# A change to a kernel

A Trainium2 kernel in raw Bass. Each change is traced through the code before it is run; then its result is given, and at the end why.

## The inputs

From the reference program:

~~~python
D_MODEL = 1024
BATCH = 1
SEQ = 256
DEPTH = 2
DEC_BATCH = 1
DEC_SEQ = 64
PAST_LEN = 512
CHUNK = 64
QBLOCK = 128
HEAD_DIM = 64
GROUP_WIDTH = D_MODEL // 4
N_GH = GROUP_WIDTH // HEAD_DIM
RMS_EPS = 1e-6
ROPE_THETA = 10000.0
LRU_WIDTH = GROUP_WIDTH
LRU_BLOCKS = N_GH
LRU_BLOCK = LRU_WIDTH // LRU_BLOCKS
CONV_W = 4
LRU_C = 8.0
MLA_HEADS = N_GH
MLA_Q_RANK = GROUP_WIDTH
MLA_KV_RANK = GROUP_WIDTH // 2
MLA_NOPE = HEAD_DIM
MLA_ROPE = HEAD_DIM // 2
MLA_V = HEAD_DIM
RET_HEADS = N_GH
RET_DK = HEAD_DIM
RET_DV = HEAD_DIM
MLSTM_HEADS = N_GH
MLSTM_DK = HEAD_DIM
MLSTM_DV = HEAD_DIM
FFN_HIDDEN = -(-8 * D_MODEL // (3 * 256)) * 256
IN_SIZES = (LRU_WIDTH, LRU_WIDTH,
            MLA_Q_RANK, MLA_KV_RANK, MLA_ROPE,
            RET_HEADS * RET_DK, RET_HEADS * RET_DK, RET_HEADS * RET_DV, RET_HEADS * RET_DV,
            MLSTM_HEADS * MLSTM_DK, MLSTM_HEADS * MLSTM_DK, MLSTM_HEADS * MLSTM_DV, MLSTM_HEADS * MLSTM_DV,
            2 * MLSTM_HEADS)
~~~

The reference program's inputs, by name, type and shape:

~~~text
x_prompt: float32 [1, 256, 1024]
x_sample: float32 [1, 64, 1024]
cache_mla_ckv: float32 [2, 1, 512, 128]
cache_mla_krope: float32 [2, 1, 512, 32]
state_lru_h: float32 [2, 1, 256]
state_lru_conv: float32 [2, 1, 3, 256]
state_ret: float32 [2, 1, 4, 64, 64]
state_mlstm_C: float32 [2, 1, 4, 64, 64]
state_mlstm_n: float32 [2, 1, 4, 64]
state_mlstm_m: float32 [2, 1, 4]
norm_mix: float32 [2, 1024]
w_in: float32 [2, 1024, 2984]
lru_conv_w: float32 [2, 4, 256]
lru_conv_b: float32 [2, 256]
lru_wa: float32 [2, 4, 64, 64]
lru_ba: float32 [2, 256]
lru_wx: float32 [2, 4, 64, 64]
lru_bx: float32 [2, 256]
lru_lambda: float32 [2, 256]
mla_q_norm: float32 [2, 256]
mla_wq_b: float32 [2, 256, 384]
mla_qn_norm: float32 [2, 64]
mla_qr_norm: float32 [2, 32]
mla_kv_norm: float32 [2, 128]
mla_kr_norm: float32 [2, 32]
mla_wkv_b: float32 [2, 128, 512]
mla_kn_norm: float32 [2, 64]
mlstm_b_if: float32 [2, 8]
out_norm: float32 [2, 1024]
w_out: float32 [2, 1024, 1024]
norm_ffn: float32 [2, 1024]
w_gu: float32 [2, 1024, 5632]
w_down: float32 [2, 2816, 1024]
~~~

## The kernel

This version passes the check below. Parts that the changes do not touch are left out, as marked.

~~~python
from contextlib import ExitStack
import numpy as np
import concourse.bass as bass
from concourse import mybir
ALU = mybir.AluOpType
ACT = mybir.ActivationFunctionType
AX = mybir.AxisListType
F32 = mybir.dt.float32
P = 128
D = 1024
KT = D // P
SEQ, DEC, PAST = 256, 64, 512
DEPTH = 2
T = SEQ + DEC
TP = 384
NT = TP // P
G = 256
H, HD = 4, 64
# ... lines 19 to 21 left out
QD = HD + ROPE
# ... lines 23 to 25 left out
AW = SEQ + DEC + CONV - 1
# ... lines 27 to 33 left out
LG = [float(np.log(1.0 - 2.0 ** (-5.0 - h))) for h in range(H)]
# ... lines 35 to 43 left out
HT = T // 2
# ... lines 45 to 50 left out
MSLOTS = 3
SCORE_PARTS = ((0, 384), (448, 64))
WARM = 12
def constants():
    parts, at, n = [], {}, 0
# ... lines 56 to 59 left out
        at[name] = (n, a.shape[1])
# ... lines 61 to 79 left out
    lg = np.log(1.0 - 2.0 ** (-5.0 - np.arange(H)))
# ... lines 81 to 99 left out
def layer_uses():
# ... lines 101 to 114 left out
    for h in range(H):
        u += [(f"ds{h}", (2 + h % 2,)), (f"do{h}", (6 + h % 2,))]
    d("rq0", "rq1", "rk0", "rk1")
    fill = [(), ("rvt0", "rvt1"), ("lx1",), ()]
    u += [("bk0", (4, 5)), ("rva", (0,)), ("bq0", (6,)), ("rvb", (1,)), ("bs0", (2, 3)), ("rvc", (7,))]
    for h in range(H):
# ... lines 121 to 131 left out
                u += [("lx0", (6,))]
        else:
# ... lines 134 to 143 stand in the diff
        u += [(f"fa{j}", (3 * (j % 2),)), (f"fb{j}", (3 * (j % 2) + 1,)), (f"fc{j}", (3 * (j % 2) + 2,))]
    for q in range(NQ):
        u += [(f"ya{q}", (3 * (q % 2),)), (f"yb{q}", (3 * (q % 2) + 1,)), (f"yc{q}", (3 * (q % 2) + 2,))]
    return u
def weight_chunks():
    c = [("ql", "w_in", C_QL, 256), ("kvr", "w_in", C_KV, 168), ("mo", "w_in", C_MO, 256),
         ("mv", "w_in", C_MV, 256), ("mq", "w_in", C_MQ, 256), ("mk", "w_in", C_MK, 256),
         ("rq", "w_in", C_RQ, 256), ("rk", "w_in", C_RK, 256), ("rv", "w_in", C_RV, 256),
         ("lx", "w_in", C_LX, 256), ("rg", "w_in", C_RG, 256), ("lg", "w_in", C_LG, 256)]
# ... lines 153 to 159 left out
LAST_USE = {"kvr": "kvr", "ql": "ql1", "mo": "moc", "mv": "mvc", "mq": "mqc", "mk": "mkc", "rq": "rq1",
            "rk": "rk1", "rg": "rgc", "rv": "rvc", "lx": "lx1", "lg": "lg1"}
# ... lines 162 to 164 left out
def build(nc, I, O):
    with ExitStack() as ctx:
        def sb(name, shape):
            return ctx.enter_context(nc.sbuf_tensor(name, shape, F32))
        sems = {}
        def sem(name):
            if name not in sems:
                sems[name] = ctx.enter_context(nc.semaphore(name))
            return sems[name]
        ring = sb("ring", [P, SLOTS, SLOT])
        cst = sb("cst", [P, NCONST])
        _, cat = constants()
        def C(name, rows=P):
            a, n = cat[name]
            return cst[0:rows, a:a + n]
        ident = C("ident")
        xT = sb("xT", [P, KT, T])
        hT = sb("hT", [P, KT, TP])
        mixT = sb("mixT", [P, KT, T])
        rstd = sb("rstd", [P, T])
        cols = sb("cols", [P, NROWS])
        bcn = sb("bcn", [P, DEPTH, KVR + 2 * ROPE])
        gq = sb("gq", [P, DEPTH])
        c8 = sb("c8", [P, DEPTH * 2])
        c16 = sb("c16", [P, DEPTH * 2])
        lamt = sb("lamt", [P, 4, DEPTH * 2])
        wqb = sb("wqb", [P, 2, H * QD])
        wkvb = sb("wkvb", [P, H * 2 * HD])
        wa = sb("wa", [P, DEPTH, 2, P])
        wx = sb("wx", [P, DEPTH, 2, P])
        pckv = sb("pckv", [P, 4, KVR])
        pkr = sb("pkr", [P, DEPTH, 4, ROPE])
# ... lines 197 to 203 stand in the diff
        AR = 10624
        arena = sb("arena", [P, AR])
        def view(base, n, **kw):
            assert base + n <= AR, (base, n)
            return arena[:, base:base + n]
# ... lines 209 to 242 left out
        lg = take(2 * AW).rearrange("p (k n) -> p k n", k=2)
# ... lines 244 to 252 left out
        WORK = 10770
        work = sb("work", [P, WORK])
# ... lines 255 to 264 left out
        raw = part(4, T)
        raws = [raw[:, n, :] for n in range(4)]
        ktm = part(NT, G)
        vaug = part(NT, H, HD + 1)
        gate = part(2, T)
# ... lines 270 to 273 left out
        wt = part(2, 576)
        vw = part(2, NT, HD + 1)
        qg = part(H, P)
        ytm_at = wk
        ytm = part(NT, H, HD)
        ybm = part(NT, H, HD)
# ... lines 280 to 283 left out
        xgm = mixT
        hp = mixT[:, :, :].rearrange("p k n -> p (k n)").rearrange("p (s k n) -> p s k n", s=4, k=4)
        pair_sums = [x.rearrange("p (s k n) -> p s k n", s=3, k=4) for x in
                     (work[:, dmx_at:dmx_at + 1536], work[:, ytm_at:ytm_at + 1536])]
        pr_sum = pr[:, 0:512].rearrange("p (k n) -> p k n", k=4)
        wqb_sum = wqb[:, :, :].rearrange("p k n -> p (k n)")[:, 0:512].rearrange("p (k n) -> p k n", k=4)
        def sums_of(name):
# ... lines 291 to 294 left out
            at = pair_sums[{"mo": 0, "mv": 1, "mq": 0, "mk": 1}[name]]
            return at[:, 0], at[:, 1], at[:, 2]
        hp4 = ktm[:, :, :].rearrange("p t n -> p (t n)")[:, 0:4 * HT].rearrange("p (k n) -> p k n", k=4)
        pair_t = sb("pair_t", [P, 4 * HT])
        pair_p1, pair_u2, pair_u34 = pair_t[:, 0:HT], pair_t[:, HT:T], pair_t[:, T:2 * T]
        pair_out = {"mo": gate[:, :, :].rearrange("p k n -> p (k n)"), "mq": raw[:, 0:2, :].rearrange("p k n -> p (k n)"),
                    "mk": raw[:, 2:4, :].rearrange("p k n -> p (k n)"), "rg": gate[:, :, :].rearrange("p k n -> p (k n)")}
        wt_pair = work[:, wt_at:wt_at + 1152]
        dhf = dh[:, :, :].rearrange("p a n -> p (a n)")
        ysq = dhf[:, 0:NT * G].rearrange("p (t h e) -> p t h e", t=NT, h=H)
        pastT = ybm[:, :, :, :].rearrange("p t h e -> p (t h e)")[:, 256:768]
# ... lines 306 to 312 stand in the diff
        mift = sb("mift", [P, NT, 64])
        bro = raw[0:H, 3, :]
        mro = sb("mro", [H, T])
        r1 = sb("r1", [H, TP])
        r2 = sb("r2", [H, T])
        r3 = sb("r3", [H, DEC + H])
        nm = sb("nm", [H, TP])
        ctm = sb("ctm", [P, NT, H])
        em = sb("em", [P, NT, H])
        glb = sb("glb", [P, H + 2 * DEC])
        ps = ctx.enter_context(nc.psum_tensor("ps", [P, 8, 512], F32))
        flat = ps[:, :, :].rearrange("p b n -> p (b n)")
        def col(name, i, rows_=P):
            return cols[0:rows_, ROWS[name] + i:ROWS[name] + i + 1]
        uses = layer_uses()
        banks = dict(uses)
# ... lines 329 to 334 left out
        before = {}
# ... lines 336 to 342 left out
        def wait_filled(eng, use, l):
            k = banks[use][0]
            eng.wait_ge(filled[k], l * nfill[k] + order[use])
        def claim(pe, use, l):
            for prev in before[use]:
                if prev is not None:
                    k = banks[prev][0]
                    pe.wait_ge(read[k], l * nfill[k] + order[prev])
                elif l > 0:
                    for k in {banks[last[b_]][0] for b_ in banks[use]}:
                        pe.wait_ge(read[k], l * nfill[k])
                else:
                    top = max(banks[use])
                    pe.wait_ge(sem("x_turned"), top + 1)
                    if 0 in banks[use]:
                        pe.wait_ge(sem("cols_ready"), 1)
        def bank(use, a, n, rows_=P):
            base = banks[use][0] * 512
            return flat[0:rows_, base + a:base + a + n]
        made = {}
        per = {}
        def need(eng, name, l, n, k=None):
            assert per.setdefault(name, n) == n, name
            eng.wait_ge(sem(name), l * n + (n if k is None else k))
        def stepper(eng, chain):
            def step(ins, name=None, bank_read=None):
                if bank_read is not None:
                    use, l = bank_read
                    k = banks[use][0]
                    ins.then_inc(read[k], 1)
                    eng.wait_ge(read[k], l * nfill[k] + order[use])
                    return
                k = name or chain
                made[k] = made.get(k, 0) + 1
                ins.then_inc(sem(k), 1)
                eng.wait_ge(sem(k), made[k])
            return step
        def now_read(eng, use):
            eng.sem_inc(read[banks[use][0]], 1)
# ... lines 382 to 394 left out
        SMALL = []
        r = ROWS
        def row(name, n, src, at=0):
            SMALL.append((rows[r[name]:r[name] + n, at:at + src.shape[-1]], src))
        row("norm_mix", DEPTH * KT, I["norm_mix"].rearrange("l (k p) -> (l k) p", p=P))
        row("norm_ffn", DEPTH * KT, I["norm_ffn"].rearrange("l (k p) -> (l k) p", p=P))
        row("out_norm", DEPTH * KT, I["out_norm"].rearrange("l (k p) -> (l k) p", p=P))
# ... lines 402 to 412 left out
        row("b_f", DEPTH, I["mlstm_b_if"][:, H:2 * H], at=32)
        GAINS, ROWLOADS, SMALL, CIN = SMALL[0], SMALL[1:], [], []
        SMALL.append((bcn[:, :, 0:KVR], I["mla_kv_norm"].partition_broadcast(P)))
        SMALL.append((bcn[:, :, KVR:KVR + ROPE], I["mla_kr_norm"].partition_broadcast(P)))
        SMALL.append((bcn[:, :, KVR + ROPE:], I["mla_qr_norm"].partition_broadcast(P)))
        SMALL.append((m0[:, :], I["state_mlstm_m"].rearrange("l b h -> (b h) l")))
        for l in range(DEPTH):
# ... lines 420 to 426 stand in the diff
            wav = I["lru_wa"][l].rearrange("(t a) i j -> a i t j", a=2)
            wxv = I["lru_wx"][l].rearrange("(t a) i j -> a i t j", a=2)
            for a in range(2):
                rs = slice(a * HD, (a + 1) * HD)
                SMALL.append((s0c[rs, l], s0v[a]))
                CIN.append((cin[rs, l, :, a, :], cv[a]))
                SMALL.append((ct[rs, l, a::2, HD], nv[a]))
                SMALL.append((wa[rs, l, :, rs], wav[a]))
                SMALL.append((wx[rs, l, :, rs], wxv[a]))
        NTABLES = 16 * (len(SMALL[5::2]) + 1)
        @block.sync
        def _(sp):
            for e in range(2):
                half = slice(e * D // 2, (e + 1) * D // 2)
                sp.dma_start(xtm[:, 1, half], I["x_prompt"][0, P:2 * P, half]).then_inc(sem(f"x_loaded{e}"), 16)
                sp.dma_start(xtm[0:DEC, 2, half], I["x_sample"][0, :, half]).then_inc(sem(f"x_loaded{e}"), 16)
# ... lines 443 to 488 left out
            for n, (a, e) in enumerate(((0, 512), (512, 768), (896, 1024), (768, 896))):
                sp.wait_ge(sem("y_out") if n < 3 else sem("y_last"), n + 2 if n < 3 else 1)
                sp.dma_start(O["yp"][0, :, a:e].rearrange("(t p) c -> p t c", p=P), yout[:, 0:2, a:e]).then_inc(
                    sem("y_written"), 16)
                if n < 2:
                    sp.wait_ge(sem("y_out_s"), n + 1)
                    sp.dma_start(O["ys"][0, :, a:e], yout[0:DEC, 2, a:e]).then_inc(sem("y_written"), 16)
# ... lines 496 to 510 left out
        def _(pool):
# ... lines 512 to 525 left out
            def pair_weights(l, i):
# ... lines 527 to 539 left out
                elif name == "rg":
                    need(pool, "y_d", l, 1)
                    wait_filled(pool, f"do{H - 1}", l)
# ... lines 543 to 550 left out
                step(tt(s4, a12, s2, ALU.subtract), "mixed")
            def mix_weights(l, i):
                name = MIX_CHUNKS[i]
# ... lines 554 to 560 stand in the diff
                    need(pool, "h_sums", l, 4)
                wait_chunk(pool, name, l)
# ... lines 563 to 568 left out
            for n, t in enumerate((rows[:, :], cin[:, :, :, :, :], ct[:, :, :, :], wa[:, :, :, :], wx[:, :, :, :])):
                nc.gpsimd.memset(t, 0.0).then_inc(sem("cleared_small"), 1)
            nout = [0]
            def out(dst, src):
                nout[0] += 1
                pool.dma_start(dst, src, allow_slow_non_contiguous=True).then_inc(sem("out_done"), 16)
# ... lines 575 to 582 left out
            for l in range(DEPTH):
# ... lines 584 to 619 left out
                both, first = slice(QD, QD + 2), slice(QD, QD + 1)
# ... lines 621 to 627 left out
                def rotate(n):
# ... lines 629 to 634 left out
                    step(nc.gpsimd.tensor_tensor(t2, t2, C("sin_f"), ALU.mult))
                    step(nc.gpsimd.tensor_tensor(raws[n], raws[n], C("cos_f"), ALU.mult))
# ... lines 637 to 643 left out
                for grp in "dc":
                    if grp == "c":
                        if l == 0:
                            pool.wait_ge(sem("tables_loaded"), NTABLES)
                        pair_weights(l, PAIRS.index("rg"))
                        need(pool, "decay_d", l, H)
# ... lines 650 to 665 stand in the diff
                for s, (pre, e) in enumerate((("p", SEQ), ("s", 323))):
                    for k in range(2):
                        out(O[pre + "_lru_conv"][l, 0, :, k * P:(k + 1) * P].rearrange("j p -> p j"),
                            xpad[:, k, e:e + 3])
                need(pool, "lru_scanned", l, 1)
                for s, (pre, e) in enumerate((("p", SEQ - 1), ("s", AW - 1))):
                    for k in range(2):
                        out(O[pre + "_lru_h"][l, :, k * P:(k + 1) * P].rearrange("b p -> p b"),
# ... lines 674 to 681 left out
                if l + 1 < DEPTH:
                    wait_filled(pool, f"yc{NQ - 1}", l)
                    for t, val in ((qh[HD:P, 0::2, :], 0.0), (qh[0:HD, 1::2, :], 0.0), (kf[:, :, T:TP], 0.0),
                                   (wt[:, :, T:576], 0.0), (qg[:, :, DEC:P], 0.0), (vaug[:, :, :, HD:HD + 1], 1.0)):
# ... lines 686 to 688 left out
        def _(pe):
            mm = nc.tensor.matmul
            def fill(ins, use):
                ins.then_inc(filled[banks[use][0]], 1)
# ... lines 693 to 726 left out
            def feature(use, l, name, c, m, right=hT, ks=range(KT)):
                if ks[0] == 0:
                    claim(pe, use, l)
                    wait_chunk(pe, name, l)
                w = chunk(name, l, 256)
                for k in ks:
                    if right is not hT:
                        if l == 0 and k < KT // 2:
                            pe.wait_ge(sem("cols_ready"), k + 2)
                        else:
                            pe.wait_ge(sem("mix_gained"), l * KT // 2 + k + 1 - (0 if l else KT // 2))
                    ins = mm(bank(use, 0, T, m), w[:, k, c:c + m], right[:, k, 0:T], start=(k == 0), stop=(k == KT - 1))
                if ks[-1] == KT - 1:
                    fill(ins, use)
            def pair_product(name, l, p, opens=False, closes=False):
                w, _ = quarters(name, l)
                s2, s3, s4 = sums_of(name)
                x, at = {1: ("a", 0), 2: ("a", 2), 6: ("a", 1), 5: ("b", 0), 7: ("b", 1), 3: ("c", 0), 4: ("c", 1)}[p]
# ... lines 745 to 749 left out
                for k in range(KT // 2):
                    left = {1: w[:, k, 0, 0, :], 2: w[:, k, 1, 0, :], 3: s4[:, k, :], 4: w[:, k, 1, 1, :],
                            5: w[:, k, 0, 1, :], 6: s2[:, k, :], 7: s3[:, k, :]}[p]
                    right = {1: hT[:, 2 * k, 0:HT], 2: hT[:, 2 * k + 1, 0:HT], 3: hT[:, 2 * k + 1, HT:T],
                             4: hp[:, 3, k, :] if name != "rg" else hp4[:, k, :],
                             5: hp[:, 0, k, :], 6: hp[:, 2, k, :], 7: hp[:, 1, k, :]}[p]
                    ins = mm(bank(use, at * HT, HT), left, right, start=(opens and k == 0), stop=(k == KT // 2 - 1),
                             skip_group_check=True)
                if closes:
                    fill(ins, use)
            def feature_pair(name, l):
# ... lines 761 to 763 left out
                a, b_, c = f"{name}a", f"{name}b", f"{name}c"
# ... lines 765 to 809 left out
            def value_tiles(which, l, p):
# ... lines 811 to 815 left out
                for t in range(NT):
                    ins = nc.tensor.transpose(bank(u, t * P, P), wt[:, p, t * P:(t + 1) * P], ident)
# ... lines 818 to 825 left out
            def causal_scores(use, l, h):
                claim(pe, use, l)
                q, k = qh[:, h, :], kf[:, h // 2, :]
# ... lines 829 to 835 stand in the diff
                o = lambda t: bank(use, t * e, e)
                mm(o(0), w[:, 0:128], vaug[:, 0, h, 0:e], start=True, stop=True)
                mm(o(1), w[:, 128:256], vaug[:, 0, h, 0:e], start=True, stop=False)
                mm(o(1), w[:, 256:384], vaug[:, 1, h, 0:e], start=False, stop=True)
                mm(o(2), w[:, 448:576], vaug[:, 2, h, 0:e], start=True, stop=False)
                mm(o(2), cross, state, start=False, stop=True)
# ... lines 842 to 851 stand in the diff
                for p in range(2):
                    for t in range(NT):
                        ins = nc.tensor.transpose(
                            bank(use, p * 512 + t * P, P),
                            src[:, t, 2 * p:2 * p + 2, :].rearrange("q a e -> q (a e)"), ident)
                fill(ins, use)
# ... lines 858 to 863 left out
            for l in range(DEPTH):
                def latents_out(tiles):
                    for i in tiles:
                        claim(pe, f"kv{i}", l)
                        lat = pastT[:, (i - 3) * P:(i - 2) * P] if i >= 3 else ckvT[:, i * P:(i + 1) * P]
                        fill(mm(bank(f"kv{i}", 0, 512), lat, wkvb[:, :], start=True, stop=True), f"kv{i}")
# ... lines 870 to 934 left out
                if l == 0:
                    pe.wait_ge(sem("small_loaded"), 16 * len(SMALL[4::2]))
# ... lines 937 to 977 left out
                for h in range(H):
                    if h + 1 < H:
                        u, name, p = (("rq1", "rq", 1), ("rk0", "rk", 0), ("rk1", "rk", 1))[h]
                        feature(u, l, name, p * P, P)
# ... lines 982 to 986 left out
                        pair_product("rv", l, 2)
                    if h == 0:
# ... lines 989 to 995 stand in the diff
                        pair_product("rv", l, 3, opens=True)
                        pair_product("rv", l, 4, closes=True)
# ... lines 998 to 1000 left out
                    elif h == 2:
                        feature("lx1", l, "lx", P, P)
# ... lines 1003 to 1008 left out
                def chunk_scores(h):
# ... lines 1010 to 1014 left out
                    mm(bank(u, 0, 128), q[:, 0:128], k[:, 0:128], start=True, stop=True)
                    mm(bank(u, 128, 256), q[:, 128:256], k[:, 0:256], start=True, stop=True)
# ... lines 1017 to 1044 left out
                for h in range(H):
# ... lines 1046 to 1051 left out
                    else:
                        need(pe, "conv_done", l, 1)
                        for t in range(2):
                            for u, w in ((f"ga{t}", wa), (f"gx{t}_", wx)):
                                claim(pe, u, l)
                                fill(mm(bank(u, 0, AW), w[:, l, t, :], xc[:, t, :], start=True, stop=True), u)
# ... lines 1058 to 1060 left out
                    if h == 0:
                        feature("lx0", l, "lx", 0, P)
                        turn_out("dT", l, ytm, "y_d")
                    weigh_values(h)
# ... lines 1065 to 1073 stand in the diff
                        claim(pe, u, l)
                    wait_chunk(pe, f"o{n // 2}", l)
                    w = chunk(f"o{n // 2}", l, 256)
                    for k in ks:
                        need(pe, f"mix{k // 2}", l, 1)
                        ins = mm(bank(u, 0, T), w[:, k, (n % 2) * P:(n % 2 + 1) * P], mixT[:, k, :],
# ... lines 1080 to 1104 stand in the diff
                    project(n, (4, 5))
                for n in range(2, 6):
                    project(n, (0, 1, 4, 5))
                for n in range(6, KT):
                    project(n, (6, 7, 2, 3, 0, 1, 4, 5))
                def product(use, l, i, p, right, opens, closes):
                    w, n = quarters(MIX_CHUNKS[i], l)
                    at = {1: 0, 2: 2, 6: 1, 5: 0, 7: 1, 3: 0, 4: 1}[p]
                    if p in (3, 5, 6, 7):
                        need(pe, "mixed", l, MADE, NPAIR + i + 1)
                    for k in range(n):
                        left = {1: w[:, k, 0, 0, :], 2: w[:, k, 1, 0, :], 3: sums[:, i % MSLOTS, 2, k, :],
                                4: w[:, k, 1, 1, :], 5: w[:, k, 0, 1, :], 6: sums[:, i % MSLOTS, 0, k, :],
                                7: sums[:, i % MSLOTS, 1, k, :]}[p]
                        ins = mm(bank(use, at * HT, HT), left, right(k), start=(opens and k == 0 and at == 0),
                                 stop=(closes and k == n - 1), skip_group_check=True)
# ... lines 1121 to 1144 left out
                def hidden_units(j):
                    wait_chunk(pe, f"f{j}", l)
                    fa, fb, fc = f"fa{j}", f"fb{j}", f"fc{j}"
                    def raw_h(jj, t):
                        def right(k):
                            if j == 1:
                                need(pe, "h_ready", l, 4, k + 1)
                            return hT[:, 2 * k + jj, t * HT:(t + 1) * HT]
                        return right
                    def h_sum(n, made_n):
                        def right(k):
                            if j == 1 and k == 0:
                                need(pe, "h_sums", l, 4, made_n)
                            return hT[:, 2 * k, HT:T] if n is None else h3[:, n, k, :]
# ... lines 1159 to 1185 left out
                for q in range(NQ):
# ... lines 1187 to 1193 left out
                    for r in range(3):
# ... lines 1195 to 1197 left out
                        def raw_a(jj, t, r=r, q=q):
                            def right(k):
                                if q == 0:
                                    need(pe, "hidden", l, FT // 2, 4 * r + k + 1)
                                return aT[:, 2 * (4 * r + k) + jj, t * HT:(t + 1) * HT]
# ... lines 1203 to 1249 left out
        def _(act):
# ... lines 1251 to 1261 left out
            def rsqrt_(l, dst, src, n, rows_=P, name=None, use=None, tmp=None):
                tmp = dst if tmp is None else tmp
                step(A(tmp, src, ACT.Ln, scale=1.0 / n, bias=eps_c[0:rows_, :]), bank_read=(use, l) if use else None)
                step(A(dst, tmp, ACT.Exp, scale=-0.5), name)
# ... lines 1266 to 1280 left out
            def mix_gains(l, tiles):
                for k in tiles:
                    A(xgm[:, k, :], xT[:, k, :], ACT.Copy, scale=col("norm_mix", l * KT + k)).then_inc(sem("mix_gained"), 1)
# ... lines 1284 to 1290 left out
            for l in range(DEPTH):
# ... lines 1292 to 1428 left out
                def conv_input(k):
# ... lines 1430 to 1432 left out
                    step(A(xpad[:, k, 262:326], bank(f"lx{k}", SEQ, DEC), ACT.Copy), "xpad")
                    now_read(act, f"lx{k}")
                def gelu_input(k):
                    wait_filled(act, f"lg{k}", l)
# ... lines 1437 to 1442 stand in the diff
                exponentials(0)
                pair_first("rv")
                need(act, "yms_d", l, 1)
                rsqrt_(l, yst[:, 1, :], yst[:, 0, :], HD, name="yrstd_d")
# ... lines 1447 to 1463 left out
                step(A(ktm[:, :, :].rearrange("p t n -> p (t n)"), bank("rkt", 0, NT * G), ACT.Copy), "ktm_c")
                now_read(act, "rkt")
                need(act, "yms_b", l, 1)
                rsqrt_(l, yst[:, 4, :], yst[:, 3, :], HD, name="yrstd_b")
# ... lines 1468 to 1472 left out
                sigmoid(raw[:, 0:2, :].rearrange("p k n -> p (k n)"), one_c[:, :], "rg_sig")
                gelu_input(0)
                if l == 0:
# ... lines 1476 to 1495 stand in the diff
                need(act, "arena_f", l, 1)
                def gate_silu(j):
# ... lines 1498 to 1507 left out
                for q in range(NQ):
                    if l == DEPTH - 1 and q == NQ - 1:
# ... lines 1510 to 1513 left out
                        step(A(yout[0:DEC, 2, 0:512], ps[0:DEC, 0, :], ACT.Copy), "y_out_s")
# ... lines 1515 to 1529 left out
            act.dma_start(O["ys"][0, :, 768:1024], yout[0:DEC, 2, 768:1024]).then_inc(sem("y_written"), 16)
        @block.vector
        def _(dve):
# ... lines 1533 to 1562 left out
            def group_tail(l, grp, y, stat):
                step(v.tensor_tensor(ysq[:, :, :, :].rearrange("p t h e -> p (t h) e"),
                                     y[:, :, :, :].rearrange("p t h e -> p (t h) e"),
                                     y[:, :, :, :].rearrange("p t h e -> p (t h) e"), ALU.mult))
                step(v.tensor_reduce(yst[:, stat, :], ysq[:, :, :, :].rearrange("p t h e -> p (t h) e"), AX.X, ALU.add),
                     f"yms_{grp}")
            def group_tail2(l, grp, y, stat):
                need(dve, f"yrstd_{grp}", l, 1)
                yv = y[:, :, :, :].rearrange("p t h e -> p (t h) e")
                step(v.tensor_tensor(yv, yv, yst[:, stat + 1, :].unsqueeze(2).broadcast_to([P, NT * H, HD]), ALU.mult),
                     f"y_{grp}")
            def group_out(l, use, k0, gated_):
                wait_filled(dve, use, l)
                for p in range(2):
                    gain = col("out_norm", l * KT + k0 + p)
                    if gated_:
                        ins = v.scalar_tensor_tensor(out=mixT[:, k0 + p, :], in0=bank(use, p * 512, T), scalar=gain,
                                                     in1=gate[:, p, :], op0=ALU.mult, op1=ALU.mult)
                    else:
                        ins = v.tensor_scalar(mixT[:, k0 + p, :], bank(use, p * 512, T), gain, None, ALU.mult)
                    if p == 0:
                        step(ins)
                    else:
                        step(ins, f"mix{k0 // 2}")
                now_read(dve, use)
# ... lines 1588 to 1614 left out
            for l in range(DEPTH):
# ... lines 1616 to 1642 left out
                def pair_result(name):
                    a, b_, c = (f"{name}{x}" for x in "abc")
# ... lines 1645 to 1656 left out
                    wait_filled(dve, b_, l)
# ... lines 1658 to 1763 left out
                if l == 0:
                    dve.wait_ge(sem("small_loaded"), 16 * len(SMALL[4::2]))
# ... lines 1766 to 1773 left out
                def tails(h, src, e):
                    end = src[:, 255::128].unsqueeze(2).broadcast_to([P, NT, e])
                    return v.tensor_tensor(vw[:, h % 2, :, 0:e], vaug[:, :, h, 0:e], end, ALU.mult)
                def decay_arg(h):
# ... lines 1778 to 1781 left out
                    for a, q0, n in ((0, 0, 256), (256, 128, 128), (448, 256, 64)):
                        step(v.tensor_tensor(dmx[:, a:a + n], r2b[h][:, q0:q0 + n], C("negmask")[:, a:a + n], ALU.add),
# ... lines 1784 to 1787 left out
                def d_values(h):
                    u = f"do{h}"
                    wait_filled(dve, u, l)
                    o = bank(u, 0, 195).rearrange("p (t e) -> p t e", t=NT)
                    rr = yst[:, 2, 0:3]
                    step(v.scalar_tensor_tensor(out=rr, in0=o[:, :, HD], scalar=-1.0, in1=em[:, :, h],
                                                op0=ALU.mult, op1=ALU.max))
                    step(v.tensor_tensor(rr, rr, o[:, :, HD], ALU.max))
                    step(v.reciprocal(rr, rr))
# ... lines 1797 to 1807 stand in the diff
                decay_arg(0)
                def key_rows():
# ... lines 1810 to 1816 left out
                for h in range(H):
                    need(dve, "decay_d", l, H, h + 1)
                    wait_filled(dve, f"ds{h}", l)
                    for a, n in SCORE_PARTS:
                        step(v.tensor_tensor(wt[:, h % 2, a:a + n], bank(f"ds{h}", a, n), dh[:, h % 2, a:a + n], ALU.mult))
                    now_read(dve, f"ds{h}")
                    step(tails(h, dh[:, h % 2, :], HD + 1), "w_d")
# ... lines 1824 to 1900 left out
                step(v.tensor_scalar(raw[:, 0:2, :].rearrange("p k n -> p (k n)"), pair_out["rg"], SIG_MIN, None, ALU.max),
# ... lines 1902 to 1905 left out
                         "ay" if t else None)
                b_out(3)
# ... lines 1908 to 1922 stand in the diff
                    wait_filled(dve, f"cs{h}", l)
                    for a, n in SCORE_PARTS:
                        step(v.tensor_tensor(wt[:, h % 2, a:a + n], bank(f"cs{h}", a, n), dec[:, h, a:a + n], ALU.mult),
                             "w_c" if a else None)
                    now_read(dve, f"cs{h}")
                fl = lambda x: x[:, :, :].rearrange("p k n -> p (k n)")
                fi = ri[:, 1, :, :].rearrange("p k n -> p (k n)")
                weights_c(0)
                weights_c(1)
                group_tail2(l, "b", ybm, 3)
                step(v.tensor_scalar(ln3[:, 2, :], fl(ay), -1.0, LN_MIN, ALU.mult, ALU.max))
                step(v.tensor_tensor(fi, fi, fl(xc), ALU.mult))
                need(dve, "aw", l, 1)
                step(v.tensor_scalar(ln3[:, 0, :], fl(aw), -1.0, 1.0, ALU.mult, ALU.add))
# ... lines 1937 to 1953 stand in the diff
                for k in range(2):
                    need(dve, "lg", l, 2, k + 1)
                step(v.memset(lg[:, :, SEQ:AS], 0.0))
                step(v.tensor_tensor(fl(gg), fl(lg), fl(lg), ALU.mult))
# ... lines 1958 to 1982 stand in the diff
                    now_read(dve, f"o{n}")
                    if n > 1:
# ... lines 1985 to 2093 left out
    arrays, ins, outs = {}, {}, {}
# ... lines 2095 to 2097 left out
        ins[name] = nc.dram_tensor(f"in_{name}", a.shape, _mybir.dt.from_np(a.dtype), kind="ExternalInput").ap()
# ... lines 2099 to 2106 left out
~~~

## The check

Each version is built for the chip and then run in the instruction-level simulator with its race detector on. The run must end, and the outputs must be finite and agree with the reference within bounds. A version can fail by a data race, a semaphore race, a deadlock, NaN or inf, wrong values, a read of memory that it has not written, or a refusal by the build. The simulator fills memory that was never written with NaN and refuses most reads of bytes that still belong to an earlier tile.

## Change 1, to the kernel above

~~~diff
--- before.py
+++ after.py
@@ -134,10 +134,9 @@
             u += [("ga0", (6,)), ("gx0_", (2,)), ("ga1", (3,)), ("gx1_", (7,)), ("rgc", (6,))]
         u += [(f"bo{h}", (7,))]
     u += [("rkt", (4, 5)), ("bT", (6, 7))]
-    for h in range(H):
-        u += [(f"cs{h}", (2 + h % 2,)), (f"co{h}", (4 + h % 2,))]
+    u += [(f"cs{h}", (2 + h % 2,)) for h in range(H)]
     d("lg0", "lg1")
-    u += [("am0", (6,)), ("am1", (7,)), ("cT", (6, 7))]
+    u += [("cp0", (4,)), ("cm0", (6,)), ("cp1", (5,)), ("am0", (7,)), ("am1", (6,)), ("cm1", (7,))]
     u += [(f"o{n}", (n,)) for n in range(KT)]
     u += [("ms2", (2,)), ("fa0", (0,)), ("fb0", (1,))]
     for j in range(1, FT):
@@ -197,7 +196,6 @@
         ct = sb("ct", [P, DEPTH, H, HD + 1])
         csn = sb("csn", [HD + 1, DEPTH, H, HD])
         s0c = sb("s0c", [P, DEPTH, 2, HD])
-        s0n = sb("s0n", [HD, DEPTH, H, HD])
         m0 = sb("m0", [H, DEPTH])
         eps_c = sb("eps_c", [P, 1])
         one_c = sb("one_c", [P, 1])
@@ -306,7 +304,10 @@
         rows = gate[0:NROWS, 0, 0:P]
         cin = ytm[:, :, :, :].rearrange("p t h e -> p (t h e)")[:, 0:DEPTH * 256].rearrange("p (l k a d) -> p l k a d", l=DEPTH, k=2, a=2)
         yst = sb("yst", [P, 6, NT * H])
-        sst = sb("sst", [HD + 1, 2, 2, HD])
+        sst = sb("sst", [P, 2, 2, HD])
+        ycm = work[:, ytm_at:ytm_at + 2 * T].rearrange("p (k n) -> p k n", k=2)
+        ysm = dhf[:, 0:2 * T].rearrange("p (k n) -> p k n", k=2)
+        NSTATE = H + 2
         gif = raw[0:H, 0, :]
         gff = raw[0:H, 1, :]
         lfr = raw[0:H, 2, :]
@@ -420,7 +421,6 @@
             SMALL.append((pkr[:, l], I["cache_mla_krope"][l, 0].rearrange("(a p) c -> p a c", p=P)))
             SMALL.append((csn[0:HD, l], I["state_mlstm_C"][l, 0].rearrange("h e d -> e h d")))
             SMALL.append((csn[HD:HD + 1, l], I["state_mlstm_n"][l]))
-            SMALL.append((s0n[:, l], I["state_ret"][l, 0].rearrange("h d e -> d h e")))
             s0v = I["state_ret"][l, 0].rearrange("(p a) d e -> a d p e", a=2)
             cv = I["state_mlstm_C"][l, 0].rearrange("(p a) e d -> a e p d", a=2)
             nv = I["state_mlstm_n"][l, 0].rearrange("(p a) d -> a d p", a=2)
@@ -554,7 +554,7 @@
                 w, n = quarters(name, l)
                 s2, s3, s4 = (sums[:, i % MSLOTS, s, 0:n, :] for s in range(3))
                 if i < MSLOTS:
-                    wait_filled(pool, "co3", l)
+                    wait_filled(pool, "cp1", l)
                 else:
                     wait_used(pool, MIX_CHUNKS[i - MSLOTS], l)
                 if i == 1:
@@ -650,16 +650,16 @@
                         wait_filled(pool, f"ds{H - 1}", l)
                         for n in range(4):
                             rotate(n)
-                    for h in range(H):
+                    for h in range(H if grp == "d" else 2):
                         if grp == "d" and h == 0:
                             pair_weights(l, PAIRS.index("rv"))
-                        need(pool, f"state_{grp}", l, H, h + 1)
+                        need(pool, f"state_{grp}", l, H if grp == "d" else 2, h + 1)
                         for s, pre in ((0, "p"), (1, "s")):
                             if grp == "d":
                                 out(O[pre + "_mC"][l, 0, h], sst[0:HD, h % 2, s, :])
                                 out(O[pre + "_mn"][l, :, h, :], sst[HD:HD + 1, h % 2, s, :])
                             else:
-                                out(O[pre + "_ret"][l, 0, h], sst[0:HD, h % 2, s, :])
+                                out(O[pre + "_ret"][l, 0, 2 * h:2 * h + 2].rearrange("h d e -> (h d) e"), sst[:, h, s, :])
                         pool.wait_ge(sem("out_done"), 16 * nout[0])
                         now_made(pool, "state_out")
                 need(pool, "lru_x_in", l, 1)
@@ -829,7 +829,7 @@
                 mm(bank(use, 0, 256), k[:, 0:128], q[:, 0:256], start=True, stop=True)
                 mm(bank(use, 256, 128), k[:, 128:256], q[:, 128:256], start=True, stop=True)
                 fill(mm(bank(use, 448, 64), k[:, 256:384], q[:, 256:320], start=True, stop=True), use)
-            def head_out(use, l, h, wready, e, state, cross, mlstm):
+            def head_out(use, l, h, wready, e, state, cross):
                 claim(pe, use, l)
                 need(pe, wready, l, H, h + 1)
                 w = wt[:, h % 2, :]
@@ -842,10 +842,37 @@
                 for s, tiles in enumerate(((0, 1), (2,))):
                     for t in tiles:
                         a, b_ = vw[:, h % 2, t, 0:e], ktm[:, t, h * HD:(h + 1) * HD]
-                        if not mlstm:
-                            a, b_ = b_, a
                         ins = mm(bank(use, 200 + 64 * s, 64, e), a, b_, start=(t == tiles[0]), stop=(t == tiles[-1]))
                 fill(ins, use)
+            def pair_out(p, l):
+                use = f"cp{p}"
+                claim(pe, use, l)
+                need(pe, "w_c", l, H, 2 * p + 2)
+                if p == 0:
+                    need(pe, "ktm_c", l, 1)
+                    need(pe, "vaug_c", l, 2)
+                    need(pe, "qg_c", l, 1)
+                def at(a, c, n):
+                    base = banks[use][0] * 512 + c
+                    return flat[a * HD:(a + 1) * HD, base:base + n]
+                def both(c, n, left, right, start, stop):
+                    for a in range(2):
+                        h = 2 * p + a
+                        ins = mm(at(a, c, n), left(h), right(a), start=start, stop=stop, skip_group_check=True)
+                    return ins
+                both(0, 256, lambda h: vaug[:, 0, h, 0:HD], lambda a: wt[:, a, 0:256], True, False)
+                both(128, 128, lambda h: vaug[:, 1, h, 0:HD], lambda a: wt[:, a, 256:384], False, True)
+                both(256, DEC, lambda h: vaug[:, 2, h, 0:HD], lambda a: wt[:, a, 448:512], False, False)
+                both(256, DEC, lambda h: s0c[:, l, p, :], lambda a: qg[:, 2 * p + a, 0:DEC], False, True)
+                for c, tiles in ((320, (0, 1)), (384, (2,))):
+                    for t in tiles:
+                        ins = both(c, HD, lambda h: ktm[:, t, h * HD:(h + 1) * HD], lambda a: vw[:, a, t, 0:HD], False,
+                                   t == tiles[-1])
+                fill(ins, use)
+            def pair_mean(p, l):
+                claim(pe, f"cm{p}", l)
+                need(pe, "c_sq", l, 2, p + 1)
+                fill(mm(bank(f"cm{p}", 0, T), C("headmean"), ysm[:, p, :], start=True, stop=True), f"cm{p}")
             def turn_out(use, l, src, ready):
                 claim(pe, use, l)
                 need(pe, ready, l, 1)
@@ -989,7 +1016,7 @@
                         need(pe, "ktm_d", l, 1)
                         need(pe, "vaug_d", l, 2)
                         need(pe, "qg_d", l, 1)
-                    head_out(f"do{h}", l, h, "w_d", HD + 1, ct[:, l, h, :], qg[:, h, :], True)
+                    head_out(f"do{h}", l, h, "w_d", HD + 1, ct[:, l, h, :], qg[:, h, :])
                 def between(h):
                     if h == 0:
                         pair_product("rv", l, 7, closes=True)
@@ -1065,9 +1092,7 @@
                 key_tiles("rkt", l, "rk_ready", 2)
                 need(pe, "rq_ready", l, 2)
                 causal_scores("cs0", l, 0)
-                need(pe, "ktm_c", l, 1)
-                need(pe, "vaug_c", l, 2)
-                need(pe, "qg_c", l, 1)
+                causal_scores("cs1", l, 1)
                 def project(n, ks):
                     u = f"o{n}"
                     if ks[0] == 6:
@@ -1080,25 +1105,24 @@
                                  start=(k == 6), stop=(k == 5), skip_group_check=True)
                     if ks[-1] == 5:
                         fill(ins, u)
-                for h in range(H):
-                    if h + 1 < H:
-                        causal_scores(f"cs{h + 1}", l, h + 1)
-                    if h < 2:
-                        feature(f"lg{h}", l, "lg", h * P, P)
-                    else:
-                        project(h - 2, (6, 7, 2, 3))
-                    head_out(f"co{h}", l, h, "w_c", HD, s0c[:, l, h // 2, :], qg[:, h, :], False)
-                    if h == 0:
-                        turn_out("bT", l, ybm, "y_b")
-                for n in range(2, 4):
+                feature("lg0", l, "lg", 0, P)
+                pair_out(0, l)
+                turn_out("bT", l, ybm, "y_b")
+                causal_scores("cs2", l, 2)
+                causal_scores("cs3", l, 3)
+                feature("lg1", l, "lg", P, P)
+                pair_mean(0, l)
+                project(0, (6, 7, 2, 3))
+                pair_out(1, l)
+                for n in range(1, 4):
                     project(n, (6, 7, 2, 3))
                 need(pe, "h_sq", l, 1)
                 for t in range(2):
                     claim(pe, f"am{t}", l)
                     fill(mm(bank(f"am{t}", 0, AW), C("headmean"), an[:, t, :], start=True, stop=True), f"am{t}")
-                for n in range(4, 6):
-                    project(n, (6, 7, 2, 3))
-                turn_out("cT", l, ytm, "y_c")
+                project(4, (6, 7, 2, 3))
+                pair_mean(1, l)
+                project(5, (6, 7, 2, 3))
                 for n in range(2):
                     project(n, (0, 1))
                 for n in range(2):
@@ -1437,6 +1461,12 @@
                     step(A(lg[:, k, 0:SEQ], bank(f"lg{k}", 0, SEQ), ACT.Copy))
                     step(A(lg[:, k, AS:AW], bank(f"lg{k}", SEQ, DEC), ACT.Copy), "lg")
                     now_read(act, f"lg{k}")
+                def pair_squares(p):
+                    wait_filled(act, f"cp{p}", l)
+                    step(A(ysm[:, p, :], bank(f"cp{p}", 0, T), ACT.Square), "c_sq")
+                def pair_rstd(p):
+                    wait_filled(act, f"cm{p}", l)
+                    rsqrt_(l, ysm[:, p, :], bank(f"cm{p}", 0, T), 1, name="c_rstd", use=f"cm{p}")
                 keys_copy(0)
                 wait_filled(act, f"do{H - 1}", l)
                 keys_copy(1)
@@ -1476,20 +1506,22 @@
                     act.wait_ge(sem("lam"), 2)
                 for t in range(2):
                     step(A(aa[:, t, :], ri[:, 0, t, :], ACT.Exp, scale=c8[:, 2 * l + t:2 * l + t + 1]))
+                pair_squares(0)
                 need(act, "ln_args", l, 1)
                 step(A(fl(ln3), fl(ln3), ACT.Ln), "ln_done")
                 gelu_input(1)
                 need(act, "av", l, 1)
                 step(A(fl(aw), fl(aw), ACT.Exp, scale=0.5), "au")
+                pair_rstd(0)
+                pair_squares(1)
                 need(act, "gelu_arg", l, 1)
                 sigmoid(fl(gg), one_c[:, :], "gelu_sig")
                 need(act, "lru_scanned", l, 1)
                 step(A(fl(an), fl(ah), ACT.Square), "h_sq")
-                need(act, "yms_c", l, 1)
-                rsqrt_(l, yst[:, 1, :], yst[:, 0, :], HD, name="yrstd_c")
                 for t in range(2):
                     wait_filled(act, f"am{t}", l)
                     rsqrt_(l, aw[:, t, :], bank(f"am{t}", 0, AW), 1, name="a_rstd", use=f"am{t}")
+                pair_rstd(1)
                 squares(l, 1)
                 norm_stat("ms2", l)
                 act.preload_act_table_set("silu_and_others")
@@ -1797,11 +1829,11 @@
                     step(v.tensor_tensor(ytm[:, :, h, :], o[:, :, 0:HD], rr.unsqueeze(2).broadcast_to([P, NT, HD]), ALU.mult))
                 def d_state(h):
                     u = f"do{h}"
-                    gstate = l * 2 * H + h
+                    gstate = l * NSTATE + h
                     if gstate >= 2:
                         dve.wait_ge(sem("state_out"), gstate - 1)
-                    step(v.tensor_copy(sst[:, h % 2, 0, :], bank(u, 200, 64, HD + 1)))
-                    step(v.scalar_tensor_tensor(out=sst[:, h % 2, 1, :], in0=csn[:, l, h, :], scalar=glb[0:HD + 1, h:h + 1],
+                    step(v.tensor_copy(sst[0:HD + 1, h % 2, 0, :], bank(u, 200, 64, HD + 1)))
+                    step(v.scalar_tensor_tensor(out=sst[0:HD + 1, h % 2, 1, :], in0=csn[:, l, h, :], scalar=glb[0:HD + 1, h:h + 1],
                                                 in1=bank(u, 264, 64, HD + 1), op0=ALU.mult, op1=ALU.add), "state_d")
                     now_read(dve, u)
                 need(dve, "vaug_d", l, 2)
@@ -1908,15 +1940,15 @@
                 group_tail(l, "b", ybm, 3)
                 dec = C("decay").rearrange("p (h n) -> p h n", h=H)
                 need(dve, "vaug_c", l, 2)
-                def c_out(h):
-                    u = f"co{h}"
-                    wait_filled(dve, u, l)
-                    step(v.tensor_copy(ytm[:, :, h, :], bank(u, 0, 192).rearrange("p (t e) -> p t e", t=NT)))
-                    dve.wait_ge(sem("state_out"), l * 2 * H + H + h - 1)
-                    step(v.tensor_copy(sst[0:HD, h % 2, 0, :], bank(u, 200, 64, HD)))
-                    step(v.scalar_tensor_tensor(out=sst[0:HD, h % 2, 1, :], in0=s0n[:, l, h, :],
-                                                scalar=float(np.exp(DEC * LG[h])),
-                                                in1=bank(u, 264, 64, HD), op0=ALU.mult, op1=ALU.add), "state_c")
+                def c_pair(p):
+                    u = f"cp{p}"
+                    need(dve, "c_sq", l, 2, p + 1)
+                    dve.wait_ge(sem("state_out"), l * NSTATE + H + p - 1)
+                    step(v.tensor_copy(sst[:, p, 0, :], bank(u, 320, 64)))
+                    step(v.scalar_tensor_tensor(out=sst[:, p, 1, :], in0=s0c[:, l, p, :],
+                                                scalar=C("cross")[:, (p + 1) * DEC - 1:(p + 1) * DEC],
+                                                in1=bank(u, 384, 64), op0=ALU.mult, op1=ALU.add), "state_c")
+                    step(v.tensor_tensor(ycm[:, p, :], gate[:, p, :], bank(u, 0, T), ALU.mult))
                     now_read(dve, u)
                 def weights_c(h):
                     step(tails(h, dec[:, h, :], HD))
@@ -1937,17 +1969,18 @@
                 step(v.tensor_scalar(ln3[:, 0, :], ln3[:, 0, :], LN_MIN, None, ALU.max))
                 need(dve, "an", l, 1)
                 step(v.tensor_scalar(ln3[:, 1, :], fl(an), -1.0, LN_MIN, ALU.mult, ALU.max), "ln_args")
-                c_out(0)
+                need(dve, "rg_sig", l, 1)
+                for p in range(2):
+                    step(v.scalar_tensor_tensor(out=gate[:, p, :], in0=gate[:, p, :], scalar=col("out_norm", l * KT + 4 + p),
+                                                in1=raw[:, p, :], op0=ALU.mult, op1=ALU.mult))
+                c_pair(0)
                 weights_c(2)
+                weights_c(3)
                 dve.wait_ge(sem("b_out"), l + 1)
                 group_out(l, "bT", 2, False)
                 need(dve, "ln_done", l, 1)
                 step(v.tensor_tensor(fl(aw), ln3[:, 0, :], ln3[:, 1, :], ALU.subtract))
                 step(v.tensor_tensor(fl(aw), fl(aw), ln3[:, 2, :], ALU.add), "av")
-                need(dve, "rg_sig", l, 1)
-                step(v.tensor_tensor(gate[:, :, :], gate[:, :, :], raw[:, 0:2, :], ALU.mult))
-                c_out(1)
-                weights_c(3)
                 step(v.memset(ah[:, :, SEQ:AS], 0.0))
                 need(dve, "au", l, 1)
                 step(v.tensor_tensor(fl(ay), fi, fl(aw), ALU.mult))
@@ -1958,25 +1991,23 @@
                 step(v.tensor_scalar(fl(gg), fl(gg), 0.044715, 1.0, ALU.mult, ALU.add))
                 step(v.scalar_tensor_tensor(out=fl(gg), in0=fl(gg), scalar=GELU, in1=fl(lg), op0=ALU.mult, op1=ALU.mult))
                 step(v.tensor_scalar(fl(gg), fl(gg), SIG_MIN, None, ALU.max), "gelu_arg")
-                c_out(2)
+                c_pair(1)
                 for k in range(2):
                     step(v.tensor_tensor_scan(ah[:, k, 0:SEQ], aa[:, k, 0:SEQ], ay[:, k, 0:SEQ], 0.0, ALU.mult, ALU.add))
                     step(v.tensor_tensor_scan(ah[:, k, AS:AW], aa[:, k, AS:AW], ay[:, k, AS:AW], col("h0", 2 * l + k),
                                               ALU.mult, ALU.add), "lru_scanned" if k else None)
-                c_out(3)
-                group_tail(l, "c", ytm, 0)
                 need(dve, "gelu_sig", l, 1)
                 step(v.tensor_tensor(fl(gg), fl(gg), fl(lg), ALU.mult))
                 for k in range(2):
                     step(v.scalar_tensor_tensor(out=gg[:, k, :], in0=gg[:, k, :], scalar=col("out_norm", l * KT + k),
                                                 in1=ah[:, k, :], op0=ALU.mult, op1=ALU.mult))
-                group_tail2(l, "c", ytm, 0)
                 for k in range(2):
                     need(dve, "a_rstd", l, 2, k + 1)
                     step(v.tensor_tensor(mixT[:, k, 0:SEQ], gg[:, k, 0:SEQ], aw[:, k, 0:SEQ], ALU.mult))
                     step(v.tensor_tensor(mixT[:, k, SEQ:T], gg[:, k, AS:AW], aw[:, k, AS:AW], ALU.mult),
                          "mix0" if k else None)
-                group_out(l, "cT", 4, True)
+                need(dve, "c_rstd", l, 2)
+                step(v.tensor_tensor(mixT[:, 4:6, :], ycm[:, :, :], ysm[:, :, :], ALU.mult), "mix2")
                 for n in range(KT):
                     wait_filled(dve, f"o{n}", l)
                     step(v.tensor_tensor(xT[:, n, :], xT[:, n, :], bank(f"o{n}", 0, T), ALU.add), "x_new")
~~~

### Trace

1. Hunks in order.
 - `layer_uses`: `co0..3` and `cT` go. `cp0`(4), `cm0`(6), `cp1`(5), `am0`(7), `am1`(6), `cm1`(7) come.
 - Buffers: `s0n` goes. `sst` grows to P partitions. `ycm` views `ytm`'s columns, `ysm` views `dhf[0:640]`, and `NSTATE` is 6.
 - Loads: one `SMALL` entry fewer per layer.
 - Pool: `mix_weights` waits for `cp1`. The retention states leave as two pair DMAs.
 - PE: `head_out` loses `mlstm`, `pair_out` and `pair_mean` are added, and the c schedule is reordered.
 - ACT: `pair_squares` and `pair_rstd` replace `yrstd_c`.
 - DVE: `c_pair` replaces `c_out`, the gate product moves earlier and takes the gain, and `mix2` comes from one product.

2. Bank order against PE issue order.
 - Bank 4: `rkt`, `cp0`, `o4`. Bank 5: `rkt`, `cp1`, `o5`.
 - Bank 6: `bT`, `cm0`, `am1`, `o6`. Bank 7: `bT`, `am0`, `cm1`, `o7`.
 - Banks 2 and 3: `cs0`/`cs1`, then `cs2`/`cs3`, then `o2`/`o3`.
 - PE issues cs0, cs1, lg0, cp0, bT, cs2, cs3, lg1, cm0, o0, cp1, o1..o3, am0, am1, o4, cm1, o5. Every bank agrees, so the `order` values match the fills.

3. Do the accumulation flags of `pair_out` hold?
 - The first `both(0, 256, ..., True, False)` starts once at partitions 0-63 and once at 64-127. The PSUM page of the Trainium skill says `first_mm` clears the bank only on the quadrants written, so a=1 does not wipe a=0.
 - Columns 128:256 then add tile 1 on set bits.
 - Columns 256:320 find clear bits, overwrite, then add the `s0c` term.
 - Columns 320:384 overwrite with t=0 and add t=1. Columns 384:448 overwrite with t=2.
 - No later start occurs in the bank. The flags are right.

4. Is the transposed product the same?
 - `vaug[:, 0, h, 0:HD]` as stationary (128×64) and `wt[:, a, 0:256]` as moving (128×256) give 64×256, feature by query. The old terms `w[:,0:128]`, `w[:,128:256]` and `w[:,256:384]` are all covered.
 - The sample uses `448:512`. Key rows 64-127 come from `kf` columns `T:TP`, which are zeroed.
 - The cross term was `cross.T @ state` and is now `state.T @ cross` with the same masked `qg`.
 - The state uses ktm as stationary and vw as moving, as the old swap gave.
 - Slot `a` equals h%2 for h=2p+a.

5. Can `weights_c(2)` or `weights_c(3)` overwrite `wt`/`vw` while PE reads? Both follow `c_pair(0)`, which has `need(dve, "c_sq", l, 2, 1)`. ACT makes that after `wait_filled(act, "cp0", l)`, which PE posts on the last matmul. Matmuls complete in order, so both slots are free.

6. Circular waits.
 - `cp0` needs w_c=2, which depends on cs0 and cs1, both issued earlier.
 - `bT` needs `y_b`, which DVE makes before `c_pair(0)`. `cs2` and `cs3` need cs0 and cs1 read, already done.
 - `cm0` claims bank 6 after DVE's `group_out(bT)`, which follows `weights_c(3)`; cs3 precedes cm0 on PE.
 - `project(0, ...)` needs mix1 from that same `group_out`.
 - `cp1` needs w_c=4, also done.
 - ACT passes `ln_args`, `lg1` and `av`, then takes cm0 and cp1. DVE posts `gelu_arg` before it waits for c_sq=2, and ACT needs `gelu_arg` only after making c_sq=2.
 - `am0` needs `h_sq`, after `lru_scanned`, after `c_pair(1)`. `cm1` needs am0 read, which ACT does before `pair_rstd(1)`.
 - No cycle appears. The `b_out` wait was already there; its source is left out.

7. Do ACT and DVE collide in bank 4 or 5? DVE reads only after `c_sq`, posted on completion of ACT's Square, and `now_read` follows DVE's last waited step. `o4` and `o5` claim after that count.

8. State slots.
 - `c_pair(0)` waits 6l+3, so d head 2 has left slot 0. `c_pair(1)` waits 6l+4, so head 3 has left slot 1.
 - For l=1, `d_state(0)` has gstate 6 and waits 5, which is c pair 0 of layer 0. `d_state(1)` waits 6.
 - Pool makes 4+2 per layer and needs `state_c` by 2. DVE posts two.
 - The DMA source `sst[:, h, s, :]` is 128×64, as is the `(h d) e` destination.

9. Does the shorter `SMALL` leave a load unordered?
 - Before, layer 0 had s0c and wa at even indices, ct and wx at odd. Now 4 pkr, 5 csn, 6 n, 7 s0c, 8 ct, 9 wa, 10 wx, 11 s0c, 12 ct, 13 wa, 14 wx.
 - PE waits for the even set (`small_loaded`) before `do0`, which covers ct and wx. Old ct was odd and was read at `do0`, so an order with the tables had to exist by then; Pool's table wait before the `rg` sums also precedes `pair_out`. That covers s0c and wa.
 - DVE reads s0c only in `c_pair`, later still. csn and n keep their parity in layer 0, and layer 1 comes after both sets.
 - Both counts fall from 12 to 11 through the same slices. The issuing loops and their `cleared_small` waits are left out; with wx now in the even set, the threshold there cannot be confirmed.

10. Are `ysm` and `ycm` free for their longer life?
 - `ysm` is written after cp0, which depends on `weights_c(0)`, after `group_tail(l, "b", ...)` finished with `ysq`.
 - Pool's first sums may start at `cp1`. The old gate was `co3`, after which `ysq` (768 columns) and `ytm` were still used, so that slot cannot overlap them. i=1 also waits for `h_sums`, after mix2.
 - `pair_rstd` overwrites `ysm[:, p]` only after cm{p} is filled. `pair_sums` users belong to the earlier phase.

11. Values.
 - `headmean` with n=1 is how the LRU heads get their mean. The pair layout has 64-partition heads, matching the old `cT`.
 - mix2 = gate·sig·gain·y·rstd with columns 4+p, as before. `rg_sig` comes early on ACT, so the moved gate product waits for nothing new.
 - The state factor is `C("cross")[:, (p+1)*DEC-1 : (p+1)*DEC]` in place of exp(64·LG[h]). The last query of a 64-token chunk carries γ^64 if `cross` is a per-pair [P, 2·DEC] table with exponent i+1. Its lines are left out; the index fits that form.

12. Operand rules. The DVE products have one PSUM input, `scalar` is [P, 1], outputs are 4-byte, and cross-partition placement starts at 0 or 64. Columns per partition fall by 512 with `s0n` gone, so space is safe.

13. Weighing. No printed line yields a fault. The riskiest new access is the reuse of `wt`/`vw` by `weights_c(2)`, closed by `need(dve, "c_sq", l, 2, p + 1)`. What remains open is the unseen `cross` table and the load queues after the parity shift. The forecast is a pass, with wrong values from `cross` as the leading alternative.

Verdict before the run: it passes the check (chance of passing: 81 in 100).

### Result

The version passed the check. It also gave the right result on a Trainium2 chip.

## Why change 1 passed

A near version failed with a data race:

~~~text
PsumBankConflict: PSUM bank conflict (core 0): DVE READ(ps) and the earlier Activation READ(ps) both use PSUM bank 4, partitions 0-31, and nothing orders them: the earlier instruction is Activation instruction #154 and engine DVE is only synchronized with Activation instructions through #149.
Prior Instruction I-6392 : ACT Activation wait:S[filled4]>=14 out=[dt.float32@work_set+6028:[[10770, 128], [1, 320]]] in=[dt.float32@ps_set+2048:[[4096, 128], [1, 320]], 0, 1, 0] func=ActivationFunctionType.Square  update:S[c_sq]++1
[cut]
~~~

From that version to this one:

~~~diff
--- before.py
+++ after.py
@@ -1943,5 +1943,5 @@
                 def c_pair(p):
                     u = f"cp{p}"
-                    wait_filled(dve, u, l)
+                    need(dve, "c_sq", l, 2, p + 1)
                     dve.wait_ge(sem("state_out"), l * NSTATE + H + p - 1)
                     step(v.tensor_copy(sst[:, p, 0, :], bank(u, 320, 64)))
@@ -1950,5 +1950,4 @@
                                                 in1=bank(u, 384, 64), op0=ALU.mult, op1=ALU.add), "state_c")
                     step(v.tensor_tensor(ycm[:, p, :], gate[:, p, :], bank(u, 0, T), ALU.mult))
-                    need(dve, "c_sq", l, 2, p + 1)
                     now_read(dve, u)
                 def weights_c(h):
~~~

`pair_out` fills one bank for two readers on different engines. ACT squares it (`A(ysm[:, p, :], bank(f"cp{p}", 0, T), ACT.Square)`), and DVE's `c_pair` reads both states and the outputs from it. The reads touch partly different columns, but the PSUM page forbids two engines in one bank × quadrant at once, reads against reads included.

`need(dve, "c_sq", l, 2, p + 1)` at the head of `c_pair` keeps them apart: the count is posted when the Square completes.

The near version began with `wait_filled(dve, u, l)`, the same event that released ACT. Its `need` for `c_sq` stood after the three DVE reads, so it guarded only `now_read`, that is, the bank's next claim by PE. The message shows ACT #154, the Square over 320 columns waiting on `S[filled4]>=14` and updating `S[c_sq]`, with DVE synchronized only through #149. The DVE read is not printed; it is likely the `tensor_copy` of `bank(u, 320, 64)` for `cp0`. The rule comes from the message and the PSUM page alike.

The accumulation holds for another reason: each head of the pair starts once, on its own two quadrants.

The trace in hindsight. The forecast was right. Step 7 decided it: DVE reads banks 4 and 5 only after `c_sq`, which is exactly what the near version lacked. Steps 3 and 8 also hold on recount: one start per head, and state waits of 6l+3 and 6l+4 with six `state_out` counts per layer. Step 1 miscounts in one place: the retention states leave as four DMAs per layer, because each of the two pairs calls `out` once for `p` and once for `s`. The verdict does not rest on that count.

Step 9 inferred the order of the `s0c` and `wa` loads from the old kernel's order of `ct` and from Pool's table wait, with the issuing loops left out. Step 11 guessed the form of the `cross` table. Step 2 said every bank agrees, although the banks of `lg0` and `lg1` are not printed. Step 10's order of `h_sums` after mix2 also rests on unseen lines. The simulator and chip results settle the `cross` values; for the load order the passing race check speaks only for the simulator.

To carry over. When a change gives a PSUM bank a second reader on another engine, check that the later reader waits for the earlier reader's completion before its first read, not just before it releases the bank.
